# A change to a kernel

A Trainium2 kernel in raw Bass. Each change is traced through the code before it is run; then its result is given, and at the end why.

## The inputs

From the reference program:

~~~python
D_MODEL = 1024
BATCH = 1
SEQ = 256
DEPTH = 2
GRID_W = 64
CTX_LEN = 256
N_MOD = 9
SC_WIDTH = 512
SC_KSIZE = 3
ML_HEADS = 4
ML_DQK = 128
ML_DV = 256
ML_CHUNK = 64
ML_QK_W = ML_HEADS * ML_DQK
ML_V_W = ML_HEADS * ML_DV
DA_HEADS = 4
DA_HALF = 64
DA_DV = 2 * DA_HALF
DA_QK_W = DA_HEADS * 2 * DA_HALF
DA_V_W = DA_HEADS * DA_DV
Q_BLOCK = 128
ROPE_BASE = 10000.0
FFN_HIDDEN = 2816
ALPHA = (2 * DEPTH) ** 0.25
BETA = (8 * DEPTH) ** -0.25
LN_EPS = 1e-5
kernel_name = 'hybrid_conv_mlstm_diffattn_prefix_block'
_drawn_inputs = setup_inputs
def setup_inputs(seed: int = 0) -> dict:
    key = jax.random.key(seed)
    ks = iter(jax.random.split(key, 32))
    def nrm(shape, s):
        return jax.random.normal(next(ks), shape, jnp.float32) * s
    n_in = sum(mixer_split_sizes())
    f_off = 3 * SC_WIDTH + 2 * ML_QK_W + 2 * ML_V_W + 2 * ML_HEADS
    forget_bias = jnp.tile(jnp.linspace(3.0, 6.0, ML_HEADS, dtype=jnp.float32), 2)
    return {
        'x': nrm((BATCH, SEQ, D_MODEL), 1.0),
        'c': nrm((BATCH, D_MODEL), 1.0),
        'ctx': nrm((BATCH, CTX_LEN, D_MODEL), 1.0),
        'c_ctx': nrm((D_MODEL,), 1.0),
        'w_ada': nrm((DEPTH, D_MODEL, N_MOD * D_MODEL), 0.5 * D_MODEL ** -0.5),
        'b_ada': nrm((DEPTH, N_MOD * D_MODEL), 0.02),
        'ln_g': 1.0 + nrm((DEPTH, 3, D_MODEL), 0.02),
        'ln_b': nrm((DEPTH, 3, D_MODEL), 0.02),
        'ffn1_up': nrm((DEPTH, D_MODEL, 2 * FFN_HIDDEN), D_MODEL ** -0.5),
        'ffn1_down': nrm((DEPTH, FFN_HIDDEN, D_MODEL), BETA * FFN_HIDDEN ** -0.5),
        'ffn2_up': nrm((DEPTH, D_MODEL, 2 * FFN_HIDDEN), D_MODEL ** -0.5),
        'ffn2_down': nrm((DEPTH, FFN_HIDDEN, D_MODEL), BETA * FFN_HIDDEN ** -0.5),
        'w_in': nrm((DEPTH, D_MODEL, n_in), D_MODEL ** -0.5),
        'b_in': nrm((DEPTH, n_in), 0.02).at[:, f_off:f_off + 2 * ML_HEADS].add(forget_bias),
        'conv_w': nrm((DEPTH, SC_KSIZE, SC_WIDTH), SC_KSIZE ** -0.5),
        'w_sc': nrm((DEPTH, SC_WIDTH, D_MODEL), BETA * SC_WIDTH ** -0.5),
        'w_ml': nrm((DEPTH, ML_V_W, D_MODEL), BETA * ML_V_W ** -0.5),
        'w_da': nrm((DEPTH, DA_V_W, D_MODEL), BETA * DA_V_W ** -0.5),
        'w_o': nrm((DEPTH, D_MODEL, D_MODEL), BETA * D_MODEL ** -0.5),
        'lam_q1': nrm((DEPTH, DA_HALF), 0.1),
        'lam_k1': nrm((DEPTH, DA_HALF), 0.1),
        'lam_q2': nrm((DEPTH, DA_HALF), 0.1),
        'lam_k2': nrm((DEPTH, DA_HALF), 0.1),
        'da_norm_g': 1.0 + nrm((DEPTH, DA_DV), 0.02),
    }
def setup_inputs(seed=0):
    import zlib
    import numpy as np
    out = dict(_drawn_inputs(seed))
    spreads = {}
    factors = {'lam_q1': 3.371, 'lam_k1': 8.0, 'lam_q2': 8.0, 'lam_k2': 8.0, 'da_norm_g': 45.346}
    for name, (base, spread) in spreads.items():
        noise = np.random.default_rng([zlib.crc32(name.encode()), seed]).standard_normal(out[name].shape)
        drawn = base * np.exp(spread * noise) if base else spread * noise
        out[name] = jnp.asarray(drawn.astype(out[name].dtype))
    for name, factor in factors.items():
        out[name] = (out[name] * factor).astype(out[name].dtype)
    return out
~~~

## The kernel

This version passes the check below. Parts that the changes do not touch are left out, as marked.

~~~python
import math
import numpy as np
import concourse.bass as bass
from concourse import mybir
F32 = mybir.dt.float32
F32R = mybir.dt.float32r
ACT = mybir.ActivationFunctionType
ALU = mybir.AluOpType
AXX = mybir.AxisListType.X
P = 128
D = 1024
KD = D // P
SEG = 256
TOK = 2 * SEG
TT = TOK // P
DEPTH = 2
FH = 2816
KF = FH // P
# ... lines 19 to 23 left out
DA_HALF = 64
ALPHA = (2 * DEPTH) ** 0.25
EPS = 1e-5
# ... lines 27 to 32 stand in the diff
CH_UP, CH_DOWN, CH_PROJ, CH_WO = 2 * KF, 4 * KD, 48, KD
BLOCK = 4 * P
ADA_BLOCKS = N_MOD * D // BLOCK
SEC = {"sb": 0, "cg": 4, "sx": 8, "mq": 12, "mk": 16, "mv": 20, "mo": 28,
       "dq": 36, "dk": 40, "dv": 44, "gs": 48, "gm": 56, "gd": 64}
ADA_OF = {(0, "up0"): 4, (0, "down0"): 13, (0, "up1"): 16, (1, "up0"): 25, (1, "down0"): 34}
UP_BODIES, DOWN_BODIES = KF // 2, KD // 2
ADA_UP = UP_BODIES - 2
ADA_DOWN = {0: 3, 1: 2}
# ... lines 42 to 44 left out
NORMS = 3 * DEPTH
# ... lines 46 to 48 left out
ITEM = [[0], [1], [2, 3], [4, 5], [6, 7]]
ITEM_OF = [0, 1, 2, 2, 3, 3, 4, 4]
CTX, LAT = (0, slice(0, SEG)), (1, slice(SEG, TOK))
def is_wo(n):
    return n % 3 == 2
def seg_order(n):
    if n >= 5:
        return [LAT]
    return [LAT, CTX] if n == 4 else [CTX, LAT]
# ... lines 58 to 64 stand in the diff
def branches(n):
    return branch_index(n, KD - 1, len(seg_order(n)) - 1) + 1
def centre_index(n, k):
    return CENTRED_WO.index(k) if is_wo(n) else k
# ... lines 69 to 75 stand in the diff
    return before(n, branches)
def added_before(n):
    return before(n, lambda m: branches(m) - 1)
def segs_before(n):
    return before(n, lambda m: len(seg_order(m)))
def items_before(n, first):
    return before(n, lambda m: len(ITEM) * len(seg_order(m)), first)
# ... lines 83 to 87 left out
    return tile * P + (16 if tile >= 36 else 0)
def bias_at(layer, tile):
    if layer == 0:
# ... lines 91 to 103 stand in the diff
            ("dk", 1), ("sx", 3), ("sb", 3), ("mo", 0), ("mo", 1),
            ("mo", 2), ("mo", 3), ("dq", 2), ("dk", 2), ("dq", 3)]
    for h in range(HEADS):
# ... lines 107 to 119 left out
    order = list(order)
# ... lines 121 to 150 left out
    order = []
# ... lines 152 to 171 left out
GATE_CHUNKS = [[step for step in order if step[0] in GATE_KN] for order in GATE_ORDERS]
# ... lines 173 to 175 left out
PLANS, PROJ_R, PROJ_A, PROJ_D = zip(*(proj_plan(order) for order in ORDERS))
# ... lines 177 to 180 left out
PROJ_BANK = [n % (2 if n in BESIDE_ML else 4) for n in range(CH_PROJ)]
SCORE_ML = (6, 7, 2, 3)
NUMERATOR = ((6, 7), (2, 3))
def bases():
    out, r, a, d = {}, 0, 4, 4
    for layer in range(DEPTH):
        for name in ("up0", "down0", "proj", "gate", "wo", "up1", "down1"):
            out[layer, name] = (r, a, d)
            kind = name.rstrip("01")
            r += {"up": CH_UP, "down": CH_DOWN, "proj": PROJ_R[layer], "gate": 6 * KD, "wo": CH_WO}[kind]
            a += {"up": KF, "down": 0, "proj": PROJ_A[layer], "gate": 3 * KD, "wo": 0}[kind]
            d += {"up": KF, "down": branches(3 * layer + (1 if name == "down0" else 3)), "proj": PROJ_D[layer],
# ... lines 193 to 198 stand in the diff
    r = base + c
    if r < LATE:
        return r % RAW, 16 * (r // RAW + 1) + 16 * step // RAW * i, r - RAW + 1 + step * i
    slot = (r - LATE) % RAW_LATE
    before = LATE // RAW if slot < RAW else 0
    return (slot, 16 * (before + (r - LATE) // RAW_LATE + 1) + 16 * step // RAW_LATE * i,
# ... lines 205 to 217 left out
def build(nc, x, c, ctx, c_ctx, w_ada, b_ada, ln_g, ln_b, ffn1_up, ffn1_down, ffn2_up, ffn2_down,
# ... lines 219 to 221 left out
    def at(name, shape, dtype, offset=None):
        size = int(np.prod(shape[1:])) * 4
        if offset is None:
            offset = spot[0]
            spot[0] += (size + 31) // 32 * 32
        return nc.alloc_sbuf_tensor_at(name, shape, dtype, offset=offset)
    h = at("h", [P, KD, TOK], F32)
    u_hi = at("u_hi", [P, KD, TOK], F32R)
    u_lo = at("u_lo", [P, KD, TOK], F32R)
    raw = at("raw", [P, RAW, D], F32)
    w_hi = at("w_hi", [P, SPLIT, D], F32R)
    w_lo = at("w_lo", [P, SPLIT, D], F32R)
# ... lines 234 to 256 left out
    region = spot[0] = (spot[0] + P - 1) // P * P
# ... lines 258 to 260 left out
    KB = 1024
# ... lines 262 to 264 left out
    g_hi = at("g_hi", [P, KF, TOK], F32R, region)
    g_lo = at("g_lo", [P, KF, TOK], F32R, region + KF * TOK * 4)
# ... lines 267 to 297 left out
    wgt_t = at("wgt_t", [P, TOK], F32, region + 75 * KB)
    junk = at("junk", [P, P], F32, region + 77 * KB)
    z_sofar = [at(f"zp{i}", [P, TOK], F32, region + (56 + 2 * i) * KB) for i in range(4)]
    z_sofar += [at("zp4", [P, TOK], F32, region + 73 * KB), at("zp5", [P, TOK], F32, region + 77 * KB + KB // 2),
                scr[5], ada_acc1]
    gated = [scr[2], scr[3], scr[4], scr[0], scr[1]]
    z_hi = at("z_hi", [P, KD, TOK], F32R, region + 64 * KB)
    z_lo = at("z_lo", [P, KD, TOK], F32R, region + 80 * KB)
# ... lines 306 to 313 stand in the diff
        return 12 * layer + i + (4 if kind == "mo" else 0)
    def raw_tiles(slot, kt_n=KD):
# ... lines 316 to 326 stand in the diff
        sem(n) for n in ("const_in", "x_landed", "rows_in", "lam_landed", "gate_in", "wg_landed"))
    raw_in = [sem(f"raw_in{i}") for i in range(RAW_LATE)]
# ... lines 329 to 332 left out
    x_turned, hi_done, lo_done, chunk_used, evac_act, evac_dve = (
        sem(n) for n in ("x_turned", "hi_done", "lo_done", "chunk_used", "evac_act", "evac_dve"))
# ... lines 335 to 337 left out
    ada_mul, ada_turned, ada_totalled = (sem(n) for n in ("ada_mul", "ada_turned", "ada_totalled"))
    ln_pivot, ln_pivot_out, ln_cent, ln_sq, ln_added, ln_rest = (
        sem(n) for n in ("ln_pivot", "ln_pivot_out", "ln_cent", "ln_sq", "ln_added", "ln_rest"))
    ln_cols, ln_mean, ln_var, ln_std, ln_inverse, ln_spread, ln_xn, half_done = (
        sem(n) for n in ("ln_cols", "ln_mean", "ln_var", "ln_std", "ln_inverse", "ln_spread", "ln_xn", "half_done"))
# ... lines 343 to 360 left out
    def wait(eng, s, value):
        if isinstance(value, int) and value <= 0:
            return
        eng.wait_ge(s, value)
    def halves(t0):
        return [(0, slice(0, SEG)), (1, slice(SEG, TOK))] if t0 == 0 else [(1, slice(SEG, TOK))]
    def t0_of(layer, x_only=True):
# ... lines 368 to 373 left out
        layer, i = (n - 1) // 3, (n - 1) % 3
# ... lines 375 to 383 left out
        layer, i = (n - 1) // 3, (n - 1) % 3
# ... lines 385 to 408 left out
    def proj_done(layer, n):
        kind, i = NTH_PROJ[n]
        _, _, a, d = PLANS[layer][kind, i]
        _, a0, d0 = BASES[layer, "proj"]
# ... lines 413 to 416 left out
    def gate_free(layer, n):
# ... lines 418 to 420 left out
        _, a0, d0 = BASES[layer, "gate"]
# ... lines 422 to 426 left out
    for layer in range(DEPTH):
# ... lines 428 to 432 left out
    block = nc.Block()
    block.__enter__()
    @block.sync
    def _(sp):
# ... lines 437 to 448 left out
        def load(place, src, kt_n):
            slot, _, split_before = place
            wait(sp, lo_done, split_before)
            sp.dma_start(raw_tiles(slot, kt_n), src).then_inc(raw_in[slot], 16)
        def ada_load(stage2, block, j, layer, first_column):
            wait(sp, ada_mul, 16 * (block - 4) + 4 * j - 4)
# ... lines 455 to 458 left out
        def up(layer, f):
# ... lines 460 to 462 left out
            def body(i):
# ... lines 464 to 468 left out
                for q in range(4):
                    load(raw_place(base, q, i, 4), columns(src, q // 2 * P + q % 2 * FH, 2 * i * P), KD)
                    if has:
                        if isinstance(i, int) and q == 0:
                            sp.wait_ge(chunk_used, base + 1)
                        ada_load(ada_in_up, block - 2 + i, q, ada_layer, ada_column)
            body(0)
            if f == 0:
                wait(sp, chunk_used, BASES[layer, "up0"][0])
# ... lines 478 to 483 left out
        def down(layer, f):
            base = BASES[layer, f"down{f}"][0]
            src = downs[f][layer].rearrange("(k p) n -> p k n", p=P)
            block = ADA_OF.get((layer, f"down{f}"))
# ... lines 488 to 494 stand in the diff
                            sp.wait_ge(g_ready, KF * (2 * layer + f + 1))
                        ada_load(ada_in_down, block + i, q - 4, block // ADA_BLOCKS, BLOCK * (block % ADA_BLOCKS + i))
            for i in range(DOWN_BODIES):
                body(i)
        def mixer(layer):
            base = BASES[layer, "proj"][0]
# ... lines 501 to 507 left out
            if base == LATE:
                sp.wait_ge(lo_done, LATE)
# ... lines 510 to 524 left out
        for layer in range(DEPTH):
# ... lines 526 to 537 left out
    def _(pe):
# ... lines 539 to 542 left out
        def turn_x(tiles):
            pe.wait_ge(x_landed, 32)
            for d in tiles:
                if d >= 4:
                    pe.wait_ge(evac_act if d % 2 == 0 else evac_dve, (d - 4) // 2 + 1)
# ... lines 548 to 569 left out
        def ada_columns(block):
            pe.wait_ge(ada_mul, 16 * (block - 3))
            if isinstance(block, int) and block == 4:
                pe.wait_ge(ada_ev, 4)
            else:
                pe.wait_ge(ada_totalled, block - 4)
# ... lines 576 to 578 left out
            m.then_inc(ada_turned, 1)
        def chunk(r, slot, bank, parts, cols_of, first=True, last=True, ready=None, signal=chunk_used,
# ... lines 581 to 587 stand in the diff
                pe.matmul(ps[bank][:, cols_of], wh, a_hi, start=a, stop=False)
                pe.matmul(ps[bank][:, cols_of], wh, a_lo, start=False, stop=False)
                m = pe.matmul(ps[bank][:, cols_of], wl, a_hi, start=False, stop=b)
                if n == len(parts) - 1:
                    m.then_inc(signal, 1)
                if n == after_k:
                    then()
        def of(hi, lo, ks, cols_of):
            return [(hi[:, k, cols_of], lo[:, k, cols_of]) for k in ks]
        def pivot(n):
            pe.wait_ge(sum_done, sums_before(n) + pivot_tiles(n))
            t = slice(norm_t0(n), TOK)
            pe.matmul(ps[6][:, t], mean_w, scr[5][:, t], start=True, stop=True).then_inc(ln_pivot, 1)
        def halves_of(seg):
            return [slice(seg.start + t * P, seg.start + (t + 1) * P) for t in range(2)]
        def statistics(n, order):
            _, seg = seg_order(n)[order]
            one = mean_w[:, 0:1]
            pe.wait_ge(ln_rest, segs_before(n) + order + 1)
            for t, tok in enumerate(halves_of(seg)):
                pe.matmul(spread_of[order][:, t:t + 1], scr[5][:, tok], one, start=True, stop=True)
            pe.wait_ge(ln_added, added_before(n) + branch_index(n, KD - 1, order))
            for t, tok in enumerate(halves_of(seg)):
                m = pe.matmul(spread_of[order][:, 2 + t:3 + t], scr[2][:, tok], one, start=True, stop=True)
            m.then_inc(ln_cols, 1)
            pe.matmul(mean_of[order][:, seg], mean_w, scr[5][:, seg], start=True, stop=True).then_inc(ln_mean, 1)
        def spread(n, order):
            _, seg = seg_order(n)[order]
            pe.wait_ge(ln_inverse, segs_before(n) + order + 1)
            for t, tok in enumerate(halves_of(seg)):
                m = pe.matmul(spread_of[order][:, tok], stat[:, order, 6 + t:7 + t].to_broadcast([P, P]), ident,
                              start=True, stop=True)
            m.then_inc(ln_spread, 1)
        def interleaved(base, n):
            orders = seg_order(n)[0:1] if n == 4 else seg_order(n)
            items = [(order, seg, k) for order, (_, seg) in enumerate(orders) for k in range(KD)]
            for step in range(len(items) + LAG[3]):
                for q in range(4):
# ... lines 626 to 628 left out
                    order, seg, k = items[nth]
# ... lines 630 to 635 left out
                    wh, wl = (w[:, (base + q) % SPLIT, k * P:(k + 1) * P] for w in (w_hi, w_lo))
# ... lines 637 to 639 left out
                    if nth == len(items) - 1:
                        m.then_inc(chunk_used, 1)
# ... lines 642 to 646 left out
        def up(layer, f, n):
            base, a0, d0 = BASES[layer, f"up{f}"]
            t = slice(t0_of(layer) if f else 0, TOK)
            block = ADA_OF.get((layer, f"up{f}"))
            if n == 0:
                pe.wait_ge(evac_act, a0)
                pe.wait_ge(evac_dve, d0)
            interleaved(base, n)
            def body(i):
                for q in range(4):
                    pe.wait_ge(evac_act if q % 2 == 0 else evac_dve, (a0 if q % 2 == 0 else d0) - 1 + 2 * i + q // 2)
# ... lines 658 to 664 left out
        def down(layer, f):
            base, a0, d0 = BASES[layer, f"down{f}"]
            t = slice(t0_of(layer) if f else 0, TOK)
            n = 3 * layer + 2 * f + 1
            pe.wait_ge(evac_act, a0 - 1)
# ... lines 670 to 676 stand in the diff
                    if isinstance(i, int) and i == 0 and q < 4:
                        pe.wait_ge(g_ready, KF * (2 * layer + f) + DOWN_K[q][-1] + 1)
                    if q % 4 == 0:
                        pe.wait_ge(evac_dve, d0 - 1 + 2 * i + q // 4)
                    part(q, i, t)
                    if q == 6 and block is not None and isinstance(i, int) and i < ADA_DOWN[layer]:
                        ada_columns(block + i)
            body(0)
# ... lines 685 to 707 stand in the diff
            r, n, _, _ = PLANS[layer][step]
            base, a0, d0 = BASES[layer, "proj"]
            t = slice(t0_of(layer, step[0] in X_ONLY), TOK)
            if n >= 4:
                earlier = [m for m in range(n) if PROJ_BANK[m] == PROJ_BANK[n]]
                pe.wait_ge(*proj_done(layer, earlier[-1]))
                if n > BESIDE_ML[-1]:
                    pe.wait_ge(hsum_ready, nth_out(layer, HEADS - 1, TT - 1) + 1)
                chunk(base + r, (base + r) % SPLIT, PROJ_BANK[n], of(u_hi, u_lo, range(KD), t), t)
            elif n == 3:
                interleaved(base, 3 * layer + 1)
        def turn_v(layer, v):
            kind, i = ("mv", v) if v < 8 else ("dv", v - 8)
            pe.wait_ge(evac_act, BASES[layer, "proj"][1] + PLANS[layer][kind, i][2] + 1)
            g = 12 * layer + v
            wait(pe, v_placed, g - 1)
# ... lines 724 to 730 left out
        def rope(layer, i):
            kind = ("dq", i) if i < 4 else ("dk", i - 4)
            pe.wait_ge(evac_act, BASES[layer, "proj"][1] + PLANS[layer][kind][2] + 1)
            g = 8 * layer + ROPES.index(i)
            wait(pe, rope_done, g - 1)
            pe.matmul(ps[6 + g % 2][:, 0:SEG], rot_w, dqk[:, i, SEG:TOK], start=True, stop=True
                      ).then_inc(rot_done, 1)
        def gates(layer):
# ... lines 739 to 751 left out
        def ml_scores(layer, head, s):
            t0 = t0_of(layer)
            u = HEADS * layer + head
            if s == 0:
# ... lines 756 to 758 left out
                for n in range(2):
                    own, row = slice(64 * n, 64 * n + 64), 64 * n + head
# ... lines 761 to 763 left out
                base, a0, d0 = BASES[layer, "proj"]
# ... lines 765 to 831 left out
        def gated_chunk(layer, step):
# ... lines 833 to 836 left out
            hi, lo = {"sc": (ysc_hi, ysc_lo), "ml": (yml_hi, yml_lo), "da": (yda_hi, yda_lo)}.get(kind, (u_hi, u_lo))
# ... lines 838 to 842 left out
            chunk(base + n, (base + n) % SPLIT, n % 4, of(hi, lo, range(GATE_KN[kind]), t), t,
                  ready=(yda_ready, 4 * layer + 1) if step == ("da", 0) else None,
                  after_k=3 if step == ("gs", 0) else None, then=lambda: (turn_v(layer, 10), turn_v(layer, 11)))
        def mixer(layer):
# ... lines 847 to 865 left out
            base, a0, d0 = BASES[layer, "wo"]
            n = 3 * layer + 2
            segs = seg_order(n)
            def part(e, i, cols_of, signal=chunk_used, ready=None, after_k=None, then=None):
                chunk(base + 4 * i + e, (base + e) % SPLIT, e, of(z_hi, z_lo, range(KD), cols_of), cols_of,
                      ready=ready, signal=signal, after_k=after_k, then=then)
            for e in range(4):
                pe.wait_ge(*gate_free(layer, 6 * KD + e))
                part(e, 0, t, ready=(z_ready, KD * layer + 1) if e == 0 else None,
                     after_k=4 if e == 3 else None, then=lambda: pivot(n))
            if len(segs) == 2:
                for e in range(4):
                    pe.wait_ge(evac_dve, d0 + 1 + e)
                    part(e, 1, segs[0][1], half_done)
                for e in range(4):
                    pe.wait_ge(evac_dve, branch_done(n, 4 + e, 0))
# ... lines 882 to 887 left out
            else:
                for e in range(4):
                    pe.wait_ge(evac_dve, d0 + 1 + e)
# ... lines 891 to 893 left out
        for layer in range(DEPTH):
# ... lines 895 to 907 left out
    def _(act):
        chain = [0]
        def link(ins):
            chain[0] += 1
# ... lines 912 to 921 stand in the diff
                return
            split(r + step * i, r % SPLIT, raw_place(base, c + SPLIT, i, step), kn)
# ... lines 924 to 932 left out
        for layer in range(DEPTH):
# ... lines 934 to 937 left out
        for half in range(2):
            for d in range(4 * half, 4 * half + 4, 2):
                act.wait_ge(x_turned, d + 1)
                act.activation(h[:, d, :], ps[d % 4][:, :], ACT.Copy).then_inc(evac_act, 1)
# ... lines 942 to 946 left out
        def modulate(n, order, ks):
            s, seg = seg_order(n)[order]
            for k in ks:
                if k == 0 and order == 0:
                    act.wait_ge(cols_mod, n + 1)
                item, done = ITEM_OF[k], u_count(n, order, 0) - 1
                if n:
                    act.wait_ge(ln_xn, xn_count(n, order, k))
                if item >= 3:
                    act.wait_ge(u_ready, done + item - 1)
                elif order:
                    act.wait_ge(u_ready, done - 1 if item < 2 else done)
                act.activation(u32_of(k), h[:, k, seg], ACT.Identity, scale=mod_a[:, k, s:s + 1],
                               bias=mod_b[:, k, s:s + 1])
                m = act.activation(u_hi[:, k, seg], h[:, k, seg], ACT.Identity, scale=mod_a[:, k, s:s + 1],
                                   bias=mod_b[:, k, s:s + 1])
                if k == ITEM[item][-1]:
                    m.then_inc(u_hi_done, 1)
# ... lines 965 to 969 left out
        def squares(n, ks, order=0):
            for k in ks:
                own = branch_index(n, k, order)
                if k < pivot_tiles(n):
                    act.wait_ge(ln_cent, KD * (n - 1) + centre_index(n, k) + 1)
                else:
                    act.wait_ge(evac_dve, branch_done(n, k, order))
                if k < full_tiles(n):
                    t, dst = slice(norm_t0(n), TOK), scr[2] if k == 0 else scr[k % 2]
# ... lines 979 to 985 stand in the diff
        def pivot_out(n):
            t = slice(norm_t0(n), TOK)
            act.wait_ge(ln_pivot, n)
            act.activation(scr[3][:, t], ps[6][:, t], ACT.Copy, scale=KD / pivot_tiles(n)).then_inc(ln_pivot_out, 1)
# ... lines 990 to 996 left out
        def up(layer, f):
            base, a0, d0 = BASES[layer, f"up{f}"]
# ... lines 999 to 1001 left out
            def body(i):
                for q in range(4):
                    ahead(base, q, i, 4)
                    act.wait_ge(chunk_used, base + q + 1 + 4 * i)
                    if q % 2 == 0:
                        act.wait_ge(evac_dve, d0 - 1 + 2 * i + q // 2)
                        act.activation(scr[q // 2][:, t0:TOK], ps[q][:, t0:TOK], ACT.Silu).then_inc(evac_act, 1)
                    else:
                        act.wait_ge(evac_dve, d0 + 1 + 2 * i + q // 2)
# ... lines 1011 to 1020 left out
        def ada_totals(block):
            act.wait_ge(ada_turned, block - 3)
            wait(act, ada_ev, block)
            for s in range(2):
                for t in range(4):
                    own = ps[4 + s][:, t * P:(t + 1) * P]
                    m = act.activation(own, own, ACT.Copy, accum_out=ada_total[:, t, s:s + 1])
            m.then_inc(ada_totalled, 1)
        def down(layer, f):
            base = BASES[layer, f"down{f}"][0]
            block = ADA_OF.get((layer, f"down{f}"))
# ... lines 1032 to 1038 stand in the diff
            body(1)
# ... lines 1040 to 1067 stand in the diff
            else:
                deviation(n, 0)
                for k in range(KD):
                    act.wait_ge(ln_xn, xn_count(n, 0, k))
                    residual(n, (k,))
        def split_y(y, src, hi, k, t0):
            act.wait_ge(yf_ready, y + 1)
            act.activation(hi[:, k, t0:TOK], src[:, t0:TOK], ACT.Copy).then_inc(y_hi_done, 1)
        def proj(layer, step):
            kind, i = step
            base, a0, d0 = BASES[layer, "proj"]
# ... lines 1079 to 1087 left out
            act.wait_ge(chunk_used, base + r + 1)
            ct, cc = bias_at(layer, SEC[kind] + i)
            bias = cols[:, ct, cc:cc + 1]
            if kind == "cg":
                dst, func = cgt[:, t0:TOK], ACT.Identity
                if i:
                    act.wait_ge(evac_dve, d0 + PLANS[layer]["sx", i - 1][3] + 1)
            elif kind == "mq":
                dst, func = qt[:, i, t0:TOK], ACT.Identity
            elif kind in ("mv", "dv"):
                v = i if kind == "mv" else 8 + i
                wait(act, v_turned, 12 * layer + v - 1)
# ... lines 1100 to 1110 left out
        def gates(layer, part):
# ... lines 1112 to 1126 left out
        def ml_scores(layer, head, s):
# ... lines 1128 to 1133 left out
            for n in range(2):
# ... lines 1135 to 1138 left out
                for b, e in found:
                    cuts = [(b, e)]
                    if diag is not None and b <= diag * P < e:
                        own = slice(diag * P, (diag + 1) * P)
# ... lines 1143 to 1287 left out
        act.wait_ge(evac_dve, 4)
        for order in range(2):
            modulate(0, order, range(KD))
        for layer in range(DEPTH):
# ... lines 1292 to 1302 left out
    def _(dve):
# ... lines 1304 to 1311 left out
            return chain[0]
        def after(value):
# ... lines 1314 to 1322 stand in the diff
                return
            split(r + step * i, r % SPLIT, raw_place(base, c + SPLIT, i, step), kn)
# ... lines 1325 to 1332 left out
        def ada_copy(block, bank, n):
            wait(dve, ada_done, block)
            dve.tensor_copy(ada_row[0:n, :], ps[bank][0:n, :]).then_inc(ada_copied, 1)
# ... lines 1336 to 1343 left out
        def ada_add(block, layer):
            dve.wait_ge(ada_totalled, block - 3)
# ... lines 1346 to 1349 left out
        def place_x(tiles):
            for d in tiles:
                dve.wait_ge(x_turned, d + 1)
                dve.tensor_copy(h[:, d, :], ps[d % 4][:, :]).then_inc(evac_dve, 1)
# ... lines 1354 to 1360 left out
        for layer in range(DEPTH):
# ... lines 1362 to 1373 left out
        def halved_biases():
            dve.wait_ge(cols_ready, 4)
            for layer in range(DEPTH):
                for kind, n in (("mo", KD), ("gs", 3 * KD)):
                    ct, cc = bias_at(layer, SEC[kind])
                    own = cols[:, ct, cc:cc + n]
# ... lines 1380 to 1401 left out
        def low_half(n, order, item):
            _, seg = seg_order(n)[order]
            ks = ITEM[item]
            k = slice(ks[0], ks[-1] + 1)
            dve.wait_ge(u_hi_done, u_count(n, order, ks[0]))
            if len(ks) == 1:
                whole = u32_of(ks[0]).unsqueeze(1)
            else:
                whole = u32[(item - 1) % 2][:, :].rearrange("p (k t) -> p k t", k=2)
            dve.tensor_tensor(u_lo[:, k, seg], whole, u_hi[:, k, seg].bitcast(F32), ALU.subtract).then_inc(u_ready, 1)
# ... lines 1412 to 1418 left out
        def add_squares(n, ks, order=0):
            for k in ks:
                own = branch_index(n, k, order)
                dve.wait_ge(ln_sq, squares_before(n) + own + 1)
                if own > 1:
                    dve.wait_ge(ln_added, added_before(n) + own - 1)
                t = slice(norm_t0(n), TOK) if k < full_tiles(n) else seg_order(n)[order][1]
                src = scr[k % 2] if k < full_tiles(n) else scr[1]
                dve.tensor_tensor(scr[2][:, t], scr[2][:, t], src[:, t], ALU.add).then_inc(ln_added, 1)
# ... lines 1428 to 1436 left out
        def late_branch(n, k, bank, order):
            dve.wait_ge(ln_cent, KD * (n - 1) + centre_index(n, k) + 1)
            segs = seg_order(n)
            for s, seg in (segs if k < full_tiles(n) else segs[order:order + 1]):
                m = dve.scalar_tensor_tensor(h[:, k, seg], ps[bank][:, seg], gate[:, k, s:s + 1], h[:, k, seg],
                                             ALU.mult, ALU.add)
            m.then_inc(evac_dve, 1)
# ... lines 1444 to 1458 left out
        def scaled(n, order, item):
            _, seg = seg_order(n)[order]
            ks = ITEM[item]
            k = slice(ks[0], ks[-1] + 1)
            dve.wait_ge(ln_spread, segs_before(n) + order + 1)
            dve.tensor_tensor(h[:, k, seg], h[:, k, seg], over(spread_of[order][:, seg], len(ks)), ALU.mult
                              ).then_inc(ln_xn, 1)
# ... lines 1466 to 1497 left out
        def gate_weights(layer):
            dve.memset(wg_hi[:, :, :].bitcast(F32), 0.0)
            link(dve.memset(wg_lo[:, :, :].bitcast(F32), 0.0))
            dve.wait_ge(wg_landed, 16 * (layer + 1))
            hi, lo = (w[:, :, :].rearrange("p k (q n) -> p k q n", q=4)[:, :, :, 0:4] for w in (wg_hi, wg_lo))
            whole = wg_in[:, :, :].rearrange("p k (q n) -> p k q n", q=4)
            link(dve.tensor_copy(hi, whole))
            dve.tensor_tensor(lo, whole, hi.bitcast(F32), ALU.subtract).then_inc(wg_ready, 1)
        def up(layer, f):
            base, a0, d0 = BASES[layer, f"up{f}"]
# ... lines 1508 to 1538 left out
        def ada_products(stage2, block, j):
            n = 16 * (block - 4) + 4 * j
            dve.wait_ge(ada_in[j % 2], 32 * (block - 4) + 16 * (j // 2) + 16)
            if j == 0:
                wait(dve, ada_turned, block - 4)
# ... lines 1544 to 1552 left out
        def down(layer, f):
            base, _, d0 = BASES[layer, f"down{f}"]
# ... lines 1555 to 1559 left out
            def body(i):
                ada = block is not None and i < ADA_DOWN[layer]
                for q in range(8):
                    if q % 4 == 3:
# ... lines 1564 to 1593 stand in the diff
                add_squares(n, (7,), 0)
# ... lines 1595 to 1628 stand in the diff
                after(taken[0])
                scaled(n, 0, 0)
                scaled(n, 0, 1)
                after(taken[1])
                for item in range(2, len(ITEM)):
                    scaled(n, 0, item)
        def split_y(y, src, hi, lo, k, t0):
            dve.wait_ge(y_hi_done, y + 1)
            dve.tensor_tensor(lo[:, k, t0:TOK], src[:, t0:TOK], hi[:, k, t0:TOK].bitcast(F32),
                              ALU.subtract).then_inc(y_ready, 1)
        def proj(layer, step):
            kind, i = step
            base, a0, d0 = BASES[layer, "proj"]
            r, n, a, d = PLANS[layer][step]
            t0 = t0_of(layer, kind in X_ONLY)
            bank = ps[PROJ_BANK[n]]
# ... lines 1645 to 1648 left out
            if kind == "mk":
                dve.wait_ge(chunk_used, base + r + 1)
                dve.tensor_scalar(kt[:, i, :], bank[:, :], bias, DQK ** -0.5, ALU.add, ALU.mult).then_inc(evac_dve, 1)
            elif kind == "sx":
                dve.wait_ge(chunk_used, base + r + 1)
# ... lines 1654 to 1659 left out
                m.then_inc(evac_dve, 1)
                dve.wait_ge(evac_dve, d0 + d + 1)
# ... lines 1662 to 1703 left out
        def gates(layer, part):
# ... lines 1705 to 1991 left out
        for order in range(2):
# ... lines 1993 to 1996 left out
        for layer in range(DEPTH):
# ... lines 1998 to 2024 left out
def kernel(**inputs):
# ... lines 2026 to 2029 left out
    for name in _INS + ["consts"]:
        a = constants() if name == "consts" else np.ascontiguousarray(inputs[name])
        arrays[f"in_{name}"] = a
        args.append(nc.dram_tensor(f"in_{name}", a.shape, mybir.dt.from_np(a.dtype), kind="ExternalInput").ap())
    args.append(nc.dram_tensor("out_0", (1, SEG, D), F32, kind="ExternalOutput").ap())
# ... lines 2035 to 2037 left out
~~~

## The check

Each version is built for the chip and then run in the instruction-level simulator with its race detector on. The run must end, and the outputs must be finite and agree with the reference within bounds. A version can fail by a data race, a semaphore race, a deadlock, NaN or inf, wrong values, a read of memory that it has not written, or a refusal by the build. The simulator fills memory that was never written with NaN and refuses most reads of bytes that still belong to an earlier tile. The race detector takes semaphore waits and drains, with what follows from them, as order. Queue order serves between TensorE's matmuls and transposes, except in the row-tile case below; on another engine it does not order a compute instruction's write after an earlier compute instruction's read, whatever the distance. It also counts as data races, when nothing orders them, two engines on one PSUM bank and 32-partition quadrant, reads included; two matmuls from different row tiles of one tiling mode into one bank and quadrant; and two Pool instructions in which different Q7 cores both read or both write the same 16 partitions, the cores being counted from each operand's start partition. A wait on an engine's compute instruction covers its earlier compute instructions. Most reads of SBUF or PSUM bytes last written under another tensor's name are refused, padding included.

## Change 1, to the kernel above

~~~diff
--- before.py
+++ after.py
@@ -27,6 +27,7 @@
 N_MOD = 9
 MODT = N_MOD * KD
 DOWN_K = [range(0, 6), range(6, 12), range(12, 17), range(17, 22)]
+LAST_K = [range(0, 6), range(6, 12), range(12, 18), range(18, 22)]
 RAW = 2
 RAW_LATE = 4
 SPLIT = 4
@@ -58,7 +59,7 @@
 def pivot_tiles(n):
     return 3 if is_wo(n) else 6
 def full_tiles(n):
-    return 4 if is_wo(n) else 7
+    return 4 if is_wo(n) else 6
 def branch_index(n, k, order):
     full = full_tiles(n)
     return k if k < full else full + order * (KD - full) + k - full
@@ -69,7 +70,7 @@
 def before(n, count, first=1):
     return sum(count(m) for m in range(first, n))
 def halves_done(n):
-    return before(n + 1, lambda m: 4 * (len(seg_order(m)) - 1))
+    return before(n + 1, lambda m: (4 if is_wo(m) else 8) * (len(seg_order(m)) - 1))
 def sums_before(n):
     return before(n, pivot_tiles)
 def squares_before(n):
@@ -91,13 +92,13 @@
         return 2, tile
     return (2, 72 + tile) if tile < 36 else (3, tile - 36)
 def proj_order(layer):
-    order = [("mq", i) for i in range(4)] + [("gates", 0)]
+    order = [("mq", i) for i in range(4)]
     for n in range(12):
         order.append(("mk", n) if n < 4 else ("mv", n - 4))
         if n >= 5:
             order.append(("turn_v", n - 5))
-        if n in (1, 3, 5):
-            order.append(("gates", (n + 1) // 2))
+        if n in (0, 2, 4, 6):
+            order.append(("gates", n // 2))
     order += [("cg", 0), ("turn_v", 7), ("sx", 0), ("ml_gates", 0), ("sb", 0)]
     fill = [("cg", 1), ("sx", 1), ("sb", 1), ("cg", 2), ("dq", 0),
             ("dk", 0), ("sx", 2), ("sb", 2), ("cg", 3), ("dq", 1),
@@ -193,6 +194,9 @@
                   "gate": 3 * KD, "wo": branches(3 * layer + 2)}[kind]
     return out, r
 BASES, CHUNKS = bases()
+def last_chunks(n):
+    return BASES[(n - 1) // 3, "down0" if n % 3 == 1 else "down1"][0] + 4 * KD - 4
+APART = {last_chunks(n) + q: (n, q) for n in range(1, NORMS) if not is_wo(n) for q in range(4)}
 LATE = BASES[DEPTH - 1, "gate"][0]
 assert LATE % RAW == 0
 def raw_place(base, c, i=0, step=0):
@@ -306,8 +310,10 @@
     qt = at("qt", [P, HEADS, TOK], F32, region + 80 * KB)
     kt = at("kt", [P, HEADS, TOK], F32, region + 88 * KB)
     dqk = at("dqk", [P, 8, TOK], F32, region + 80 * KB)
-    wg_hi = at("wg_hi", [P, KD, P], F32R, region + 88 * KB)
-    wg_lo = at("wg_lo", [P, KD, P], F32R, region + 92 * KB)
+    wg_hi = at("wg_hi", [P, KD, P], F32R, region + 56 * KB)
+    wg_lo = at("wg_lo", [P, KD, P], F32R, region + 60 * KB)
+    apart_hi = at("apart_hi", [P, 6, P], F32R, region + 88 * KB)
+    apart_lo = at("apart_lo", [P, 6, P], F32R, region + 92 * KB)
     def value_bank(v):
         return (6 if v < 8 else 4) + v % 2
     def y_number(layer, kind, i):
@@ -316,11 +322,42 @@
         if slot < RAW:
             return raw[:, slot, :].rearrange("p (k n) -> p k n", n=P)[:, 0:kt_n, :]
         return h[:, 0:kt_n, (slot - RAW) * P:(slot - RAW + 1) * P]
-    def split_tiles(w, slot):
-        return w[:, slot, :].rearrange("p (k n) -> p k n", n=P)
+    def is_apart(r):
+        return isinstance(r, int) and r in APART
+    def apart_rows(r):
+        n, q = APART[r]
+        return slice(3 * q - 3, 3 * q - 3 + len(LAST_K[q]) // 2), seg_order(n)[1][1]
+    def split_views(r, slot, raw_slot, kn):
+        raw_view = raw_tiles(raw_slot, kn)
+        if not is_apart(r):
+            hi, lo = (w[:, slot, :].rearrange("p (k n) -> p k n", n=P)[:, 0:kn, :] for w in (w_hi, w_lo))
+        elif APART[r][1] == 0:
+            hi, lo = apart_hi[:, :, :], apart_lo[:, :, :]
+        else:
+            own, seg = apart_rows(r)
+            hi, lo = u_hi[:, own, seg], u_lo[:, own, seg]
+            raw_view = raw[:, raw_slot, 0:kn * P].rearrange("p (k n) -> p k n", n=2 * P)
+        return hi, lo, raw_view
+    def weight_tiles(r, slot, k):
+        own = slice(k * P, (k + 1) * P)
+        if not is_apart(r):
+            return w_hi[:, slot, own], w_lo[:, slot, own]
+        if APART[r][1] == 0:
+            return apart_hi[:, k, :], apart_lo[:, k, :]
+        rows_of, seg = apart_rows(r)
+        own = slice(seg.start + k % 2 * P, seg.start + (k % 2 + 1) * P)
+        return u_hi[:, rows_of.start + k // 2, own], u_lo[:, rows_of.start + k // 2, own]
+    def down_kn(c, apart=False):
+        return len((LAST_K if apart else DOWN_K)[c % 4])
+    def split_room(r):
+        if is_apart(r):
+            return last_chunks(APART[r][0]) + 4 - 4 * KD
+        if is_apart(r - SPLIT):
+            return r - 2 * SPLIT + 1
+        return r - SPLIT + 1
     ps = [nc.alloc_psum_tensor(f"ps{i}", [P, 512], F32) for i in range(8)]
     mean_of, spread_of = (ps[6], ps[4]), (ps[7], ps[5])
-    LAST_DOWN = 5
+    LAST_DOWN = (4, 5)
     def sem(name):
         return nc.alloc_semaphore(name)
     const_in, x_landed, rows_in, lam_landed, gate_in, wg_landed = (
@@ -488,7 +525,7 @@
             def body(i):
                 ada = block is not None and isinstance(i, int) and i < ADA_DOWN[layer]
                 for q in range(8):
-                    ks = DOWN_K[q % 4]
+                    ks = (LAST_K if is_apart(base + 8 * i + q) else DOWN_K)[q % 4]
                     load(raw_place(base, q, i, 8), columns(src[:, ks[0]:ks[-1] + 1, :], q // 4 * P, 2 * i * P), len(ks))
                     if ada and q >= 4:
                         if q == 4:
@@ -581,7 +618,7 @@
                   after_k=None, then=None):
             pe.wait_ge(lo_done, r + 1)
             for n, (a_hi, a_lo) in enumerate(parts):
-                wh, wl = w_hi[:, slot, n * P:(n + 1) * P], w_lo[:, slot, n * P:(n + 1) * P]
+                wh, wl = weight_tiles(r, slot, n)
                 a, b = first and n == 0, last and n == len(parts) - 1
                 if ready is not None:
                     pe.wait_ge(ready[0], ready[1] + n)
@@ -670,7 +707,9 @@
             pe.wait_ge(evac_dve, d0 - 1)
             block = ADA_OF.get((layer, f"down{f}"))
             def part(q, i, cols_of, signal=chunk_used, bank=None, after_k=None, then=None):
-                chunk(base + q + 8 * i, (base + q) % SPLIT, q // 4 if bank is None else bank, of(g_hi, g_lo, DOWN_K[q % 4], cols_of), cols_of,
+                r = base + q + 8 * i
+                ks = (LAST_K if is_apart(r) else DOWN_K)[q % 4]
+                chunk(r, (base + q) % SPLIT, q // 4 if bank is None else bank, of(g_hi, g_lo, ks, cols_of), cols_of,
                       first=(q % 4 == 0), last=(q % 4 == 3), signal=signal, after_k=after_k, then=then)
             def body(i):
                 for q in range(8):
@@ -685,23 +724,29 @@
             body(1)
             body(2)
             i = DOWN_BODIES - 1
+            segs = seg_order(n)
             pe.wait_ge(evac_dve, d0 - 1 + 2 * i)
-            for q in range(4):
-                part(q, i, t)
-                if q == 0:
-                    pivot(n)
-            pe.wait_ge(evac_dve, d0 - 1 + 2 * i + 1)
-            segs = seg_order(n)
             if len(segs) == 2:
+                for q in range(8):
+                    if q == 4:
+                        pe.wait_ge(evac_dve, d0 - 1 + 2 * i + 1)
+                    part(q, i, segs[0][1], half_done)
+                    if q == 0:
+                        pivot(n)
+                if block is not None:
+                    pe.wait_ge(ada_totalled, block + ADA_DOWN[layer] - 4)
+                part(0, i, segs[1][1], bank=LAST_DOWN[0], after_k=4, then=lambda: statistics(n, 0))
+                part(1, i, segs[1][1], bank=LAST_DOWN[0], after_k=3, then=lambda: spread(n, 0))
+                for q in range(2, 8):
+                    part(q, i, segs[1][1], bank=LAST_DOWN[q // 4])
+            else:
+                for q in range(4):
+                    part(q, i, t)
+                    if q == 0:
+                        pivot(n)
+                pe.wait_ge(evac_dve, d0 - 1 + 2 * i + 1)
                 for q in range(4, 8):
-                    part(q, i, segs[0][1], half_done)
-                part(4, i, segs[1][1], bank=LAST_DOWN, after_k=4, then=lambda: statistics(n, 0))
-                part(5, i, segs[1][1], bank=LAST_DOWN, after_k=3, then=lambda: spread(n, 0))
-                for q in range(6, 8):
-                    part(q, i, segs[1][1], bank=LAST_DOWN)
-            else:
-                for q in range(4, 8):
-                    part(q, i, segs[0][1], bank=LAST_DOWN)
+                    part(q, i, segs[0][1], bank=LAST_DOWN[1])
                 statistics(n, 0)
                 spread(n, 0)
         def proj(layer, step):
@@ -912,10 +957,11 @@
             ins.then_inc(act_chain, 1)
             act.wait_ge(act_chain, chain[0])
         def split(r, slot, place, kn=KD):
-            wait(act, chunk_used, r - SPLIT + 1)
+            wait(act, chunk_used, split_room(r))
             raw_slot, landed, _ = place
             act.wait_ge(raw_in[raw_slot], landed)
-            act.activation(split_tiles(w_hi, slot)[:, 0:kn, :], raw_tiles(raw_slot, kn), ACT.Copy).then_inc(hi_done, 1)
+            hi, _, whole = split_views(r, slot, raw_slot, kn)
+            act.activation(hi, whole, ACT.Copy).then_inc(hi_done, 1)
         def ahead(base, c, i=0, step=0, kn=KD):
             r = base + c + SPLIT
             if isinstance(i, int) and r + step * i >= CHUNKS:
@@ -979,7 +1025,7 @@
                     earlier = k - 2
                 else:
                     t, dst = seg_order(n)[order][1], scr[1]
-                    earlier = own - 1 if k > full_tiles(n) else full_tiles(n) - 1
+                    earlier = own - 1
                 if k and earlier > 0:
                     act.wait_ge(ln_added, added_before(n) + earlier)
                 act.activation(dst[:, t], h[:, k, t], ACT.Square).then_inc(ln_sq, 1)
@@ -1032,7 +1078,7 @@
             n = 3 * layer + 2 * f + 1
             def body(i):
                 for q in range(8):
-                    ahead(base, q, i, 8)
+                    ahead(base, q, i, 8, down_kn(q))
                     if q == 6 and block is not None and isinstance(i, int) and i < ADA_DOWN[layer]:
                         ada_totals(block + i)
             body(0)
@@ -1040,28 +1086,31 @@
             body(2)
             i = DOWN_BODIES - 1
             sqrt_table()
-            ahead(base, 0, i, 8)
+            two = len(seg_order(n)) == 2
+            ahead(base, 0, i, 8, down_kn(0, two))
             pivot_out(n)
             squares(n, (0, 1))
-            ahead(base, 1, i, 8)
+            ahead(base, 1, i, 8, down_kn(1, two))
             squares(n, (2, 3))
-            ahead(base, 2, i, 8)
+            ahead(base, 2, i, 8, down_kn(2, two))
             squares(n, (4, 5))
-            ahead(base, 3, i, 8)
-            squares(n, (6,))
-            squares(n, (7,), 0)
-            if len(seg_order(n)) == 2:
+            ahead(base, 3, i, 8, down_kn(3, two))
+            squares(n, (6, 7))
+            if two:
                 deviation(n, 0)
                 ahead(base, 4, i, 8)
                 modulate(n, 0, (0,))
                 ahead(base, 5, i, 8)
-                modulate(n, 0, (1, 2, 3))
+                modulate(n, 0, (1,))
+                ahead(base, 6, i, 8)
+                squares(n, (6,), 1)
+                modulate(n, 0, (2, 3))
+                ahead(base, 7, i, 8)
+                modulate(n, 0, (4, 5))
                 squares(n, (7,), 1)
-                ahead(base, 6, i, 8)
-                modulate(n, 0, (4, 5))
+                modulate(n, 0, (6,))
                 deviation(n, 1)
-                ahead(base, 7, i, 8)
-                modulate(n, 0, (6, 7))
+                modulate(n, 0, (7,))
                 modulate(n, 1, range(KD))
                 if f:
                     silu_table()
@@ -1314,9 +1363,9 @@
             dve.wait_ge(dve_chain, value)
         def split(r, slot, place, kn=KD):
             dve.wait_ge(hi_done, r + 1)
-            wait(dve, chunk_used, r - SPLIT + 1)
-            dve.tensor_tensor(split_tiles(w_lo, slot)[:, 0:kn, :], raw_tiles(place[0], kn),
-                              split_tiles(w_hi, slot)[:, 0:kn, :].bitcast(F32), ALU.subtract).then_inc(lo_done, 1)
+            wait(dve, chunk_used, split_room(r))
+            hi, lo, whole = split_views(r, slot, place[0], kn)
+            dve.tensor_tensor(lo, whole, hi.bitcast(F32), ALU.subtract).then_inc(lo_done, 1)
         def ahead(base, c, i=0, step=0, kn=KD):
             r = base + c + SPLIT
             if isinstance(i, int) and r + step * i >= CHUNKS:
@@ -1564,30 +1613,29 @@
                         e = q // 4
                         dve.wait_ge(chunk_used, base + q + 1 + 8 * i)
                         add_branch(2 * i + e, e, t0, d0 + e + 1 + 2 * i, s0 + e + 2 * i)
-                    ahead(base, q, i, 8)
+                    ahead(base, q, i, 8, down_kn(q))
                     if ada and q in ADA_STEP:
                         ada_products(ada_in_down, block + i, ADA_STEP[q])
                 if ada:
                     ada_add(block + i, block // ADA_BLOCKS)
             body(0)
-            if f == 0:
-                gate_weights(layer)
             body(1)
             body(2)
             i = DOWN_BODIES - 1
-            ahead(base, 0, i, 8)
+            two = len(seg_order(n)) == 2
+            ahead(base, 0, i, 8, down_kn(0, two))
             centre(n, (0, 1, 2, 3))
-            ahead(base, 1, i, 8)
+            ahead(base, 1, i, 8, down_kn(1, two))
             centre(n, (4, 5, 6, 7))
             add_squares(n, (1, 2))
-            ahead(base, 2, i, 8)
+            ahead(base, 2, i, 8, down_kn(2, two))
             add_squares(n, (3, 4))
-            ahead(base, 3, i, 8)
+            ahead(base, 3, i, 8, down_kn(3, two))
             add_squares(n, (5,))
-            dve.wait_ge(chunk_used, base + 8 * i + 4)
-            late_branch(n, 6, 0, 0)
-            add_squares(n, (6,))
-            if len(seg_order(n)) == 2:
+            if two:
+                dve.wait_ge(half_done, halves_done(n) - 4)
+                late_branch(n, 6, 0, 0)
+                add_squares(n, (6,), 0)
                 dve.wait_ge(half_done, halves_done(n))
                 late_branch(n, 7, 1, 0)
                 add_rest(n, 7, 0)
@@ -1595,34 +1643,42 @@
                 variance(n, 0)
                 inverse(n, 0)
                 taken = take_mean(n, 0, 0, 4)
-                ahead(base, 4, i, 8)
                 after(taken)
                 scaled(n, 0, 0)
                 scaled(n, 0, 1)
+                ahead(base, 4, i, 8)
+                low_half(n, 0, 0)
                 taken = take_mean(n, 0, 4, KD)
-                low_half(n, 0, 0)
                 ahead(base, 5, i, 8)
+                low_half(n, 0, 1)
+                dve.wait_ge(chunk_used, base + 8 * i + 4)
+                late_branch(n, 6, LAST_DOWN[0], 1)
                 scaled(n, 0, 2)
-                low_half(n, 0, 1)
+                ahead(base, 6, i, 8)
+                add_squares(n, (6,), 1)
                 after(taken)
                 scaled(n, 0, 3)
                 low_half(n, 0, 2)
+                scaled(n, 0, 4)
+                ahead(base, 7, i, 8)
+                low_half(n, 0, 3)
                 dve.wait_ge(chunk_used, base + 8 * i + 8)
-                late_branch(n, 7, LAST_DOWN, 1)
+                late_branch(n, 7, LAST_DOWN[1], 1)
                 add_rest(n, 7, 1)
-                scaled(n, 0, 4)
                 add_squares(n, (7,), 1)
-                ahead(base, 6, i, 8)
-                low_half(n, 0, 3)
                 variance(n, 1)
                 inverse(n, 1)
-                ahead(base, 7, i, 8)
                 low_half(n, 0, 4)
                 taken = take_mean(n, 1, 0, 4), take_mean(n, 1, 4, KD)
                 all_items(n, 1, taken)
+                if f == 0:
+                    gate_weights(layer)
             else:
+                dve.wait_ge(chunk_used, base + 8 * i + 4)
+                late_branch(n, 6, 0, 0)
+                add_squares(n, (6,))
                 dve.wait_ge(chunk_used, base + 8 * i + 8)
-                late_branch(n, 7, LAST_DOWN, 0)
+                late_branch(n, 7, LAST_DOWN[1], 0)
                 add_rest(n, 7, 0)
                 add_squares(n, (7,), 0)
                 taken = without_mean(n, 0)
~~~

### Trace

1. Hunks in order.
- `LAST_K` added, lengths 6, 6, 6, 4.
- `full_tiles` 7→6 for down norms; `halves_done` counts 8 per two-segment down.
- `proj_order`: the gates parts move to after n = 0, 2, 4, 6.
- `last_chunks`/`APART`: chunks base+28..31 of the downs of norms 1, 3, 4.
- `wg_hi`/`wg_lo` move from region+88/92 KB to 56/60 KB; `apart_hi`/`apart_lo` (3 KB each) take 88/92 KB.
- New helpers for split views, weight tiles and room; `LAST_DOWN` becomes banks 4 and 5.
- SP loads by `LAST_K` for apart chunks; PE `chunk` and the last down body rewritten.
- ACT `split`, `squares` and last body, and DVE `split` and last body, reordered; `gate_weights` moved to the end.

2. `APART` numbers. NORMS is 6, so n = 1, 3, 4, each with two segments. CH_DOWN is 32 and last_chunks = base+28, which is q = 4..7 of body i = 3. SP tests `is_apart(base + 8 * i + q)` and indexes `[q % 4]`; PE does the same. ACT and DVE pass `down_kn(0..3, two)` for r = base+28..31. Norm 6 has one segment, `two` is false, and `DOWN_K` is used on all four engines. `LAST_K` covers 0..21 once.

3. Shapes. For q = 1, rows are 0:3 of `u_hi`, 256 columns of the second segment, shape [P,3,256]; raw is `0:768` viewed with n = 256, also [P,3,256]. For q = 3, rows are 6:8 and raw is 512 wide. `weight_tiles` takes row start+k//2 and half k%2, the same order. All these r lie below LATE, so raw slots are 0 or 1 and the raw indexing is in range.

4. Are the bytes under the apart weights free? `split_room` gives base+28+4-32 = base, so ACT and DVE wait until every chunk before this down is used. The up matmuls were the last readers of `u_hi`/`u_lo`, and they had waited for u_ready, so DVE's own reads are covered too. g_hi and g_lo are 44 KB each and end at 88 KB, so `apart_hi` starts just past g_lo. Earlier kt, dqk and z_lo users at 88..96 KB precede that chunk count. Each apart tile is written under its own name before the matmul's `lo_done` wait.

5. When are they overwritten? `modulate(n, 0, ...)` writes only the first segment's columns. `modulate(n, 1, ...)` waits for ln_xn of order 1, which DVE increments after `dve.wait_ge(chunk_used, base + 8 * i + 8)` = base+32. All second-pass reads have finished by then. The order-1 low halves follow the same wait.

6. Slots of chunks base+24..27 must survive both passes. First reuse is r = base+32..35, where `is_apart(r - SPLIT)` holds and room is r-7 = base+25..28. That is the second-pass increment of the same slot's chunk. First-pass parts signal half_done instead, so chunk_used cannot be early. From r = base+36 the old rule gives base+33, correct.

7. half_done: norm 1 gives 8, norm 2 adds 4 for wo, norm 3 reaches 20, norm 4 reaches 28. DVE waits at halves−4 for bank 0 and at halves for bank 1; PE issues q = 0..3 into bank 0 and then q = 4..7 into bank 1. The counts agree.

8. PSUM banks 4 and 5. PE waits `ada_totalled` ≥ block+ADA_DOWN−4: for block 13, 12, which is block 15's count of 15−3. Norm 3 has no ada block; does bank 4 then collide with up1's totals on ACT? Reaching lo_done for base+24 requires later ACT splits, whose hi_done covers ACT's earlier totals. Does `statistics(n, 1)`, which writes banks 4 and 5, overtake the late branches? It waits `ln_rest` for order 1, incremented after late_branch 6 and 7 of order 1. `statistics(n, 0)` inside part 0 uses banks 6 and 7, so its start flags do not touch the open group in bank 4; the Trainium skill's PSUM page limits the clearing to the written bank and quadrants.

9. Branch indices. With full = 6, tiles 6 and 7 of order 0 are 6, 7 and of order 1 are 8, 9; `branches` is 10, and evac_dve bases grow through the same function. DVE issues late branches 6(0), 7(0), 6(1), 7(1), and ACT squares use the same order. `earlier = own - 1`: square 6(0) waits five adds, so add 5 has released scr[1]; 7(0) waits six, 6(1) seven, 7(1) eight. For wo at k = 4 order 1 the wait rises from 3 to 7; the adds of order 0 are already queued ahead by index, so the order closes.

10. Last-body progress. ACT and DVE `ahead` 0..3 finish the splits to base+31 before any half wait; square 4 needs add 2 and square 5 add 3, both before DVE's `ahead` 3 completes. Then late 6(0), add 6, late 7(0), add_rest and add 7 feed statistics; variance, ACT deviation, inverse and spread follow inside parts 0 and 1. DVE `ahead` 4 needs chunk_used base+25, given when part 0 ends.

11. The interleaving continues: ACT `ahead` 4, modulate 0, `ahead` 5, modulate 1, `ahead` 6, square 6(1), modulate 2–3, `ahead` 7, modulate 4–5, square 7(1), modulate 6, deviation 1, modulate 7. DVE: `low_half` 0 after `ahead` 4, `low_half` 1 after `ahead` 5, late 6(1), scaled 2, `ahead` 6, add 6(1), scaled 3, `low_half` 2, scaled 4, `ahead` 7, `low_half` 3, late 7(1). Every wait points to an item earlier in the other list. Modulate 4–5 needs u_ready done+2 and modulate 6 needs done+3, both already produced. As before, `variance(n, 1)` precedes `low_half` 4.

12. `wg` at 56..64 KB lies inside g_lo (44..88 KB). The old place in body 0 would destroy g_lo, but `gate_weights` now follows the base+32 wait, so all g_lo reads are over. zp0..3 also lie at 56..64 KB and belong to the later gate phase. Whether another tensor is written there before the gates matmuls is in lines left out.

13. Gates after ("mk", 0): kt at 88 KB no longer overlaps wg, so that order is harmless. The third part now follows turn_v 1, which uses bank 7; the gates' banks and waits are left out. SP's mixer lines for the proj loads are also left out. No printed line shows a conflict.

14. `ahead` with smaller kn reads just the loaded tiles; the last body's `ahead` 4..7 keep KD for the next phase, whose loads are full. In norm 6's branch DVE reads banks 0 and 5, as PE writes them.

15. Weighing: no printed line yields a fault. The riskiest new access is the apart weights in the second segment of `u_hi`/`u_lo`, closed by `split_room` before and the chunk_used base+32 wait after. The unseen gate-phase placement is the remaining risk. The forecast is that the version passes.

Verdict before the run: it passes the check (chance of passing: 75 in 100).

### Result

The version passed the check. It also gave the right result on a Trainium2 chip.

## Why change 1 passed

A near version deadlocked:

~~~text
DeadlockException: Deadlock detected!
simulate(): machine quiescent with 46 timeline(s) still parked — deadlock:
  core 0 I-13274: parked on SemWait { wait: SyncWait { sync_type: semaphore, id: 145, ant_name: Some("ln_var"), wait_mode: sem_ge_imm, wait_value: Some(2), wait_reg: None }, receive_overhead_ns: 8 }
  core 0 I-16934: parked on SemWait { wait: SyncWait { sync_type: semaphore, id: 152, ant_name: Some("u_hi_done"), wait_mode: sem_ge_imm, wait_value: Some(15), wait_reg: None }, receive_overhead_ns: 7 }
[cut]
~~~

From that version to this one:

~~~diff
--- before.py
+++ after.py
@@ -1667,7 +1667,7 @@
                 add_rest(n, 7, 1)
                 add_squares(n, (7,), 1)
-                low_half(n, 0, 4)
                 variance(n, 1)
                 inverse(n, 1)
+                low_half(n, 0, 4)
                 taken = take_mean(n, 1, 0, 4), take_mean(n, 1, 4, KD)
                 all_items(n, 1, taken)
~~~

The place most easily broken is the crossing between ACT and DVE at the end of the last down body. ACT runs `modulate(n, 0, (6,))`, `deviation(n, 1)`, `modulate(n, 0, (7,))`. Item 4 holds tiles 6 and 7, and `m.then_inc(u_hi_done, 1)` fires only at its last tile, so it sits behind `deviation(n, 1)`. On DVE `low_half(n, 0, 4)` waits for that increment. This version issues `variance(n, 1)` first, so the deviation can go, tile 7 follows, and the low half is met.

The near version put `low_half(n, 0, 4)` ahead of `variance(n, 1)`. For n = 1, norm 0 gives 2 × 5 = 10 item increments and items 0 to 4 five more: the message's `u_hi_done` value 15. The `ln_var` value 2 fits order 1 of norm 1, since `before` counts norms from 1. The parked pair is likely DVE in `low_half` (I-16934) and ACT in `deviation(n, 1)` (I-13274); the message names no engine, and the body of `deviation` is left out.

The rule comes from the code: each engine's list is in order, so a wait must not stand before the instruction that its producer waits for.

The trace in hindsight. The forecast was right. Step 11 decided it: it lists ACT's "modulate 6, deviation 1, modulate 7" and says "variance(n, 1) precedes low_half 4". It does not say why that order is needed, its DVE list stops at late 7(1), and it leans on "As before"; the riskiest access named in step 15 lies elsewhere.

Two false steps. Step 13, "The third part now follows turn_v 1": the third part, `("gates", 2)`, comes at n = 4, before any `turn_v`; the fourth, `("gates", 3)`, follows `turn_v` 1. Step 12, "The old place in body 0": the removed `gate_weights(layer)` stood between `body(0)` and `body(1)`; the conclusion holds, because the later bodies still read `g_lo`.

The counts of steps 2 to 10 recount correctly. Steps 12 and 13 rested on left-out lines for the later users of 56 to 64 KB and the gates' banks; the pass settles those doubts for the checker, and the reported correct run shows the right result on a chip.

To carry over. When two engines' in-order lists are re-interleaved, check for each wait that the producing instruction does not stand behind a wait on something the waiting engine issues later. Where a group signals only at its last tile, place that tile, not the group's first.
